# A change to a kernel

A Trainium2 kernel in Tile. Each change is traced through the code before it is run; then its result is given, and at the end why.

## The inputs

From the reference program:

~~~python
D_MODEL = 1024
BATCH = 1
SEQ = 512
DEPTH = 2
GRID_W = 64
CTX_LEN = 256
N_BRANCH = 4
BRANCH_W = 512
HY_CH = 512
HY_ORDER = 2
HY_BANDS = 16
HY_EMB = 1 + 2 * HY_BANDS
HY_FFN = 64
HY_MIN_DECAY = 3.07
HY_MAX_DECAY = 15.35
GA_HEADS = 4
GA_KV = 2
GA_HD = 128
ML_HEADS = 4
ML_HD = 128
ML_CHUNK = 64
ML_GATES = 2 * 2 * ML_HEADS
WA_HEADS = 8
WA_KV = 2
WA_HD = 64
WINDOW = 128
Q_BLOCK = 128
ROPE_BASE = 10000.0
D_FF = 4 * D_MODEL
EPS = 1e-6
NEG_INF = -1e30
HY_COLS = 3 * HY_CH
GA_COLS = (GA_HEADS + 2 * GA_KV) * GA_HD
ML_COLS = 4 * ML_HEADS * ML_HD + ML_GATES
WA_COLS = (WA_HEADS + 2 * WA_KV) * WA_HD
GATE_COLS = N_BRANCH * D_MODEL
N_IN = HY_COLS + GA_COLS + ML_COLS + WA_COLS + GATE_COLS
kernel_name = "hybrid_parallel_gated_diffusion_block"
_first_inputs = setup_inputs
_narrow_inputs = setup_inputs
~~~

The reference program's inputs, by name, type and shape:

~~~text
x: float32 [1, 512, 1024]
c: float32 [1, 1024]
ctx: float32 [1, 256, 1024]
c_ctx: float32 [1024]
w_mod: float32 [2, 1024, 6144]
b_mod: float32 [2, 6144]
ln1_g: float32 [2, 1024]
ln2_g: float32 [2, 1024]
w_in: float32 [2, 1024, 9488]
hy_conv_w: float32 [2, 3, 1536]
hy_conv_b: float32 [2, 1536]
hy_pe_w1: float32 [2, 33, 64]
hy_pe_b1: float32 [2, 64]
hy_freq: float32 [2, 2, 64]
hy_pe_w2: float32 [2, 64, 64]
hy_pe_b2: float32 [2, 64]
hy_pe_w3: float32 [2, 64, 2048]
hy_decay: float32 [2, 2048]
hy_skip: float32 [2, 2, 512]
ga_q_g: float32 [2, 128]
ga_k_g: float32 [2, 128]
ml_conv_w: float32 [2, 3, 1024]
ml_conv_b: float32 [2, 1024]
ml_gate_b: float32 [2, 16]
ml_norm_g: float32 [2, 512]
wa_sink: float32 [2, 8]
w_up: float32 [2, 4, 512, 1024]
w_out: float32 [2, 1024, 1024]
mlp_w1: float32 [2, 1024, 4096]
mlp_b1: float32 [2, 4096]
mlp_w2: float32 [2, 4096, 1024]
mlp_b2: float32 [2, 1024]
final_g: float32 [1024]
~~~

## The kernel

This version passes the check below. Parts that the changes do not touch are left out, as marked.

~~~python
import itertools
import math
from collections import deque
from contextlib import ExitStack
import numpy as np
import concourse.bass as bass
import concourse.tile as tile
from concourse import mybir
from concourse._compat import with_exitstack
F32 = mybir.dt.float32
F32R = mybir.dt.float32r
I32 = mybir.dt.int32
AF = mybir.ActivationFunctionType
ALU = mybir.AluOpType
AX = mybir.AxisListType
PSUM = bass.MemoryType.PSUM
DRAM = bass.MemoryType.DRAM
P = 128
D = 1024
KD = D // P
SEQ = 512
CTX = 256
TOT = SEQ + CTX
DEPTH = 2
EPS = 1e-6
NEG = -1e30
HY0, GA0, ML0, WA0, GT0 = 0, 1536, 2560, 4624, 5392
LAT = (0, SEQ)
CTXS = (SEQ, CTX)
NT, NS = 17, 8
LEAD = 7.0
PACE = {"hy0": 6, "hy1": 0}
WT = {"wa1": 4.0, "wa2": 1.2, "waq": 6.0, "wak": 3.0, "gap": 5.0, "gaq": 2.0, "ga1": 4.0, "ga2": 1.4, "gas": 6.0,
     "mla": 5.0, "mlb": 3.5, "mlc": 1.7, "mld": 4.0, "mlh": 5.0, "ml1": 1.0, "ml2": 5.0, "ml3": 2.5, "hy1": 3.0, "hy2": 1.6, "hy3": 4.5, "hy4": 5.0, "hy5": 3.0,
     "sp1": 3.0, "sp2": 2.5, "sp3": 1.2, "sp4": 0.5, "eager": 1, "hold": 0.5, "lr": 7.0, "ns": 2.5, "nm": 3.0}
MAGIC = 12582912.0
class Unit:
    def __init__(self, lab, body, pre=None, kind=None, end=False, after=0.0):
        self.lab, self.body, self.pre, self.kind, self.end, self.after = lab, body, pre, kind, end, after
        self.loaded = False
VROWS = [
# ... lines 42 to 45 left out
def host_constants():
# ... lines 47 to 50 left out
    c["mask_w"] = np.where(np.abs(s - rel) <= P, 0.0, NEG).astype(f4)
    pos = np.arange(SEQ)
    row, col = (pos // 64).astype(f4), (pos % 64).astype(f4)
    for nm, hd in (("ga", 128), ("wa", 64)):
        q = hd // 4
        inv = (np.float32(10000.0) ** (-np.arange(q, dtype=f4) / f4(q))).astype(f4)
        cos, sin = np.zeros((P, SEQ), f4), np.zeros((P, SEQ), f4)
        for p in range(P):
            d = p % hd
# ... lines 60 to 63 left out
    for n in (SEQ, CTX):
        N = 2 * n
# ... lines 66 to 87 left out
def hybrid_block(ctx: ExitStack, tc: tile.TileContext, I, C, out, dbg=None, stop=None):
    nc = tc.nc
    dbg = dbg or {}
    cp = ctx.enter_context(tc.tile_pool(name="const", bufs=1))
    hp = ctx.enter_context(tc.tile_pool(name="hpool", bufs=1))
    rp = ctx.enter_context(tc.tile_pool(name="raw", bufs=4))
    wp = ctx.enter_context(tc.tile_pool(name="wsplit", bufs=6))
    sp = ctx.enter_context(tc.tile_pool(name="slots", bufs=1))
    tp = ctx.enter_context(tc.tile_pool(name="tiny", bufs=18))
    pp = ctx.enter_context(tc.tile_pool(name="psum", bufs=1, space=PSUM))
    dp = ctx.enter_context(tc.tile_pool(name="scratch", bufs=1, space=DRAM))
    cnt, ph, clk, last, busy = [0], ["pre"], [0.0], [None], [False]
    def uid(s):
        cnt[0] += 1
        return f"{ph[0]}__{s}_{cnt[0]}"
    def slot(dt=F32, name="s"):
        return sp.tile([P, TOT], dt, tag="t", name=uid(name), bufs=NT)
    def big(dt=F32, name="s"):
        return sp.tile([P, 1024], dt, tag="s", name=uid(name), bufs=NS)
    def tiny(w, name="t"):
        return tp.tile([P, w], F32, tag=f"t{w}", name=uid(name))
    def p2():
        return pp.tile([P, 1024], F32, tag="p2", name=uid("p2"), bufs=2)
    def p1():
        return pp.tile([P, 512], F32, tag="p1", name=uid("p1"), bufs=2)
    def pf1():
        return pp.tile([P, 512], F32, tag="m", name=uid("m"), bufs=2)
    def yslot():
        return sp.tile([P, TOT], F32R, tag="y", name=uid("y"), bufs=8)
    def fslot(name):
        return sp.tile([P, TOT], F32, tag="y", name=uid(name), bufs=8)
    def gslot():
        return sp.tile([P, TOT], F32, tag="g", name=uid("g"), bufs=4)
    def acc_tile(segs, filler=False):
        if filler:
            return [(t0, n, pf1()[:, :n]) for t0, n in segs]
        w, t = span(segs), p2()
        return [(w.start, w.stop - w.start, t[:, w])]
    def dram(shape, name):
        return dp.tile(shape, F32, tag=name, name=name)
    def dump(name, ap, dst=None):
        if name in dbg:
            nc.sync.dma_start(dbg[name] if dst is None else dst(dbg[name]), ap)
    def const(name, shape, src=None, dt=F32, eng=None):
        t = cp.tile(shape, dt, tag=name, name=name)
        if src is not None:
            (eng or nc.sync).dma_start(t, src)
        return t
    def ts(o, i, a, b, op0, op1=None, eng=None):
        if op1 is None:
            (eng or nc.vector).tensor_scalar(o, i, a, None, op0)
        else:
            (eng or nc.vector).tensor_scalar(o, i, a, b, op0, op1)
    def tt(o, a, b, op, eng=None):
        (eng or nc.vector).tensor_tensor(o, a, b, op)
    def stt(o, a, s, b, op0, op1):
        nc.vector.scalar_tensor_tensor(o, a, s, b, op0, op1)
    def act(o, i, f, bias=0.0, scale=1.0, accum=None):
        if accum is None:
            nc.scalar.activation(o, i, f, bias=bias, scale=scale)
        else:
            nc.scalar.activation(o, i, f, bias=bias, scale=scale, accum_out=accum)
    def low(H, L, src, heng=None, leng=None):
        if heng is nc.vector:
            nc.vector.tensor_copy(H, src)
        else:
            nc.scalar.copy(H, src)
        tt(L, src, H.bitcast(F32), ALU.subtract, eng=leng)
    def after(ins, prev):
        if prev is not None:
            tc.add_manual_dep(ins.ins, prev.ins.name, mybir.DependencyInfo(
                mybir.DependencyClass.NoSync, mybir.DependencyReason.DATA), reason="order")
    def in_order(ins, cost):
        after(ins, last[0])
        last[0] = ins
        clk[0] += cost
    def mm(ps, a, b, start, stop_, pos=None):
        n = int(np.prod(ps.shape[1:]))
        if a.dtype == F32R:
            cost = n * (0.43e-3 if n >= 256 else 1.7e-3)
        else:
            cost = max(n * 1.7e-3, 0.214)
        if pos is None:
            in_order(nc.tensor.matmul(ps, lhsT=a, rhs=b, start=start, stop=stop_), cost)
        else:
            in_order(nc.tensor.matmul(ps, lhsT=a, rhs=b, start=start, stop=stop_, tile_position=pos),
                     cost * ps.shape[0] / P)
    def mm3(ps, a, b, start, stop_):
        mm(ps, a[0], b[0], start, False)
        mm(ps, a[0], b[1], False, False)
        mm(ps, a[1], b[0], False, stop_)
    def tr(o, i):
        n = i.partition_size() if hasattr(i, "partition_size") else i.shape[0]
        in_order(nc.tensor.transpose(o, i, ident[:n, :n]), 0.109)
# ... lines 182 to 193 left out
    accd = dram([KD, P, TOT], "accd")
    rowd = [dram([8, 776], f"rowd{l}") for l in range(DEPTH)]
    spec = {}
    for l, n in ((0, SEQ), (0, CTX), (1, SEQ)):
        spec[l, n] = dram([2, 4, n // P, 2, P, P], f"spec{l}_{n}")
    vbase, r0 = {}, 0
    for nm, cnt_ in VROWS:
# ... lines 201 to 203 left out
    EARLY = 56
    def load_vectors(l):
        vt = cp.tile([P, 256], F32, tag=f"vec{l}", name=f"vec{l}")
        raw = []
        def loads(early, eng):
            if not raw:
                raw.extend([slot(name="vraw"), slot(name="vraw")])
                nc.gpsimd.memset(raw[1][:, :P], 0.0)
            for nm, k in VROWS:
# ... lines 213 to 220 left out
                o = 0
                while o < k:
                    m = min(k - o, P - (b + o) % P)
                    ins = eng.dma_start(raw[(b + o) // P][(b + o) % P : (b + o) % P + m, :P], src[o : o + m, :])
                    if not early:
                        after(ins, newest[0])
                    o += m
        def turn(early):
            ps = p1()
            if early:
                tr(ps[:, 0:EARLY], raw[0][0:EARLY, :P])
                nc.vector.tensor_copy(vt[:, 0:EARLY], ps[:, 0:EARLY])
                return
            for j in range(2):
                tr(ps[:, j * P : (j + 1) * P], raw[j][:, :P])
            nc.vector.tensor_copy(vt[:, EARLY:256], ps[:, EARLY:256])
        return vt, loads, turn
    def vcol(vt, nm, i=0):
        b = vbase[nm] + i
        return vt[:, b : b + 1]
    def rawtile():
        return rp.tile([P, 512], F32, tag="raw", name=uid("raw"))
    def whalf():
        return [wp.tile([P, 512], F32R, tag=f"w{x}", name=uid(f"w{x}")).rearrange("p (k n) -> p k n", k=4) for x in "HL"]
    newest = [None]
    def load(src):
        raw = rawtile().rearrange("p (k n) -> p k n", k=4)
        if callable(src):
            src(raw)
        else:
            newest[0] = nc.sync.dma_start(raw, src.rearrange("(k p) n -> p k n", p=P))
        H, L = whalf()
        low(H, L, raw, leng=nc.gpsimd)
        return H, L
    def wcols(src, x):
        return src[512 * x : 512 * x + 512]
    def proj(ps, halves, mov):
        last_ = len(halves) - 1
        for x, half in enumerate(halves):
            if half is None:
                continue
            H, L = half
            for t0, n, ap in ps:
                for a, c in [(t0, n)] if n <= 512 else [(t0, 512), (t0 + 512, n - 512)]:
                    for k in range(4):
                        bH, bL = mov(4 * x + k)
                        mm3(ap[:, a - t0 : a - t0 + c], (H[:, k, :], L[:, k, :]), (bH[:, a : a + c], bL[:, a : a + c]),
                            x == 0 and k == 0, x == last_ and k == 3)
                    yield 0.0
    def now(g):
        for lat in g:
            clk[0] += lat or 0.0
    def span(segs):
        a = min(s[0] for s in segs)
        b = max(s[0] + s[1] for s in segs)
        return slice(a, b)
    def rsqrt_cols(o, src, n, scale=1.0):
        a, y, t = tiny(8, "ra"), tiny(8, "ry"), tiny(8, "rt")
        A, Y, T = a[:, :n], y[:, :n], t[:, :n]
        ts(A, src, scale, EPS, ALU.mult, ALU.add)
        ts(Y.bitcast(I32), A.bitcast(I32), -0.5, float(0x5F3759DF), ALU.mult, ALU.add)
        ts(A, A, -0.5, None, ALU.mult)
        for i in range(3):
            tt(T, Y, Y, ALU.mult)
            tt(T, T, A, ALU.mult)
            stt(o if i == 2 else Y, T, 1.5, Y, ALU.add, ALU.mult)
    def bcast_cols(ps, cols, n):
        for j in range(n):
            mm(ps[:, j * P : (j + 1) * P], cols[:, j : j + 1].to_broadcast([P, P]), ident, True, True)
# ... lines 290 to 294 left out
    def silu_c():
        act(cc[0:16, 128:256], cc[0:16, :P], AF.Silu)
    def turn_c():
        pcc = p1()
        tr(pcc[:, 0:16], cc[0:16, 128:256])
        nc.vector.tensor_copy(scp[:, :, 0:2], pcc[:, 0:16].rearrange("p (v k) -> p k v", v=2))
    sinks = [const(f"sink{l}", [P, 16]) for l in range(DEPTH)]
    for l in range(DEPTH):
        nc.sync.dma_start(sinks[l][:, 0:8], I["wa_sink"][l : l + 1, :].partition_broadcast(P))
    modT = [const(f"modT{l}", [P, 48, 2]) for l in range(DEPTH)]
    def mod_finish(l, vt, j, ev):
        pm = pf1()
        for b in range(4):
            tr(pm[:, b * P : (b + 1) * P], ev[:, b * P : (b + 1) * P])
        bb = vbase["b_mod"] + 4 * j
        s4 = tiny(8, "s4").rearrange("p (b v) -> p b v", b=4)
        nc.vector.tensor_reduce(s4, pm.rearrange("p (b g v) -> p b v g", b=4, g=4)[:, :, 0:2, :], AX.X, ALU.add)
        tt(modT[l][:, 4 * j : 4 * j + 4, :], s4, vt[:, bb : bb + 4].unsqueeze(2).to_broadcast([P, 4, 2]), ALU.add)
    def mod_block(l, vt, j):
        S = {}
        def pre(b, x):
            def f():
                S[b, x] = rawtile().rearrange("p (k n) -> p k n", k=4)
                c0 = j * 512 + b * P
                nc.sync.dma_start(S[b, x], I["w_mod"][l][512 * x : 512 * x + 512, c0 : c0 + P].rearrange("(k p) n -> p k n", p=P))
            return f
        def body(b, x):
            if x == 0:
                S["ps"] = pf1()
                if b == 0:
                    S["ev"] = gslot()
            ps, rv = S["ps"], S.pop((b, x))
            for g in range(4):
                mm(ps[32 * g : 32 * g + 32, 0:P], scp[:, 4 * x + g, :], rv[:, g, :], x == 0, x == 1, pos=(0, 32 * g))
            if x:
                nc.scalar.copy(S["ev"][:, b * P : (b + 1) * P], ps[:, 0:P])
            return
            yield
        def finish():
            mod_finish(l, vt, j, S["ev"])
            return
            yield
# ... lines 337 to 339 left out
    def mod_scale(l, vt, which, gname):
        t = cp.tile([P, KD, 2], F32, tag=f"msc{l}{which}", name=f"msc{l}_{which}")
        g = vt[:, vbase[gname] : vbase[gname] + KD].unsqueeze(2).to_broadcast([P, KD, 2])
        stt(t, modT[l][:, which * 8 : which * 8 + 8, :], 1.0, g, ALU.add, ALU.mult)
        return t
    def rms_stat(xs, segs, got, by_seg=False):
        w = span(segs)
        a = slot(name="ssq")
        if by_seg:
            order = [(k, slice(t0, t0 + n)) for t0, n in segs for k in range(KD)]
        else:
            order = [(k, w) for k in range(KD - 1)] + [(KD - 1, slice(t0, t0 + n)) for t0, n in segs]
        for k, q in order:
            if k == 0:
                act(a[:, q], xs[0][:, q], AF.Square)
            else:
                s2 = slot(name="sq")
                act(s2[:, q], xs[k][:, q], AF.Square)
                tt(a[:, q], a[:, q], s2[:, q], ALU.add, eng=nc.gpsimd if k % 3 == 0 and not by_seg else None)
        yield 8.0
        ps, pb, r = p1(), p2(), tiny(8, "r")
        for t0, n in segs:
            for j in range(t0 // P, (t0 + n) // P):
                mm(ps[:, j : j + 1], a[:, j * P : (j + 1) * P], inv_d, True, True)
            js = slice(t0 // P, (t0 + n) // P)
            rsqrt_cols(r[:, js], ps[:, js], js.stop - js.start)
        yield WT["ns"]
        bcast_cols(pb, r, w.stop // P)
        got.append(pb)
    def norm_mod(xs, segs, pb, sc, sh, hH, hL):
        w = span(segs)
        pc = slot(name="rs")
        tail = {}
        def turn(e, ins):
            after(ins, tail.get(e))
            tail[e] = ins
        A, V, G = nc.scalar, nc.vector, nc.gpsimd
        for x in range(2):
            for t0, n in segs:
                q, v = slice(t0, t0 + n), 0 if t0 == 0 else 1
                ks = range(4 * x, 4 * x + 4)
                T = {}
                col = lambda m, k: m[:, k, v : v + 1]
                for k in ks:
                    T[k] = slot(name="nt")
                def first(k):
                    if k % 4 == 3:
                        turn("P", G.tensor_tensor(T[k][:, q], xs[k][:, q], pc[:, q], ALU.mult))
                    else:
                        turn("V", V.scalar_tensor_tensor(T[k][:, q], xs[k][:, q], col(sc, k), pb[:, q], ALU.mult, ALU.mult))
                def second(k):
                    t, H, L = T[k][:, q], hH[:, k, q], hL[:, k, q]
                    if k % 4 == 3:
                        turn("A", A.activation(t, t, AF.Identity, bias=col(sh, k), scale=col(sc, k)))
                        turn("A", A.copy(H, t))
                        turn("P", G.tensor_tensor(L, t, H.bitcast(F32), ALU.subtract))
                    else:
                        turn("A", A.activation(H, t, AF.Identity, bias=col(sh, k)))
                        turn("V", V.scalar_tensor_tensor(L, t, col(sh, k), H.bitcast(F32), ALU.add, ALU.subtract))
                if x == 0:
                    turn("A", A.copy(pc[:, q], pb[:, q]))
                first(4 * x + 3)
                first(4 * x)
                first(4 * x + 1)
                second(4 * x)
                first(4 * x + 2)
                second(4 * x + 1)
                second(4 * x + 2)
                second(4 * x + 3)
        yield WT["nm"]
    def conv3(u, ps, w0, w1, w2, b):
        cuts = []
        for t0, n, ap in ps:
            cuts += [(t0, n, ap)] if n <= 512 else [(t0, 512, ap[:, :512]), (t0 + 512, n - 512, ap[:, 512:])]
        for t0, n, ap in cuts:
            e = t0 + n
            act(u[:, t0:e], ap, AF.Identity, bias=b, scale=w1)
            stt(u[:, t0 + 1 : e], ap[:, : n - 1], w0, u[:, t0 + 1 : e], ALU.mult, ALU.add)
            stt(u[:, t0 : e - 1], ap[:, 1:], w2, u[:, t0 : e - 1], ALU.mult, ALU.add)
    rs_t, ntn = {}, {}
    def sine(o, src, b, fr, n):
        a, r = fslot(name="sa"), fslot(name="sr")
        A, R = a[0:64, :n], r[0:64, :n]
        ts(A, src, b, fr, ALU.add, ALU.mult)
        ts(R, A, 1.0 / (2 * math.pi), MAGIC, ALU.mult, ALU.add)
        ts(R, R, MAGIC, None, ALU.subtract)
        c1 = 6.28125
        c2 = float(np.float32(2 * math.pi - c1))
        stt(A, R, -c1, A, ALU.mult, ALU.add)
        stt(A, R, -c2, A, ALU.mult, ALU.add)
        ts(A, A, 3.1415925, -3.1415925, ALU.min, ALU.max)
        return nc.scalar.activation(o, A, AF.Sin, bias=0.0, scale=1.0)
    def filter_hidden(l, n, eng):
        zt, mw = fslot(name="zt"), fslot(name="mw")
        eng.dma_start(zt[0:33, :n], C[f"zt{n}"])
        eng.dma_start(mw[0:33, 0:64], I["hy_pe_w1"][l])
        eng.dma_start(mw[0:64, 64:128], I["hy_pe_w2"][l])
        cols = tiny(8, "fcol")
        for j, src in enumerate((I["hy_pe_b1"][l], I["hy_pe_b2"][l], I["hy_freq"][l, 0], I["hy_freq"][l, 1])):
            eng.dma_start(cols[0:64, j : j + 1], src.rearrange("(p o) -> p o", o=1))
        yield 5.0
        ps = pf1()
        mm(ps[0:64, :n], mw[0:33, 0:64], zt[0:33, :n], True, True)
        h1 = fslot(name="h1")
        sine(h1[0:64, :n], ps[0:64, :n], cols[0:64, 0:1], cols[0:64, 2:3], n)
        yield 6.0
        ps = pf1()
        mm(ps[0:64, :n], mw[0:64, 64:128], h1[0:64, :n], True, True)
        h2, h2s = fslot(name="h2"), yslot()
        sine(h2[0:64, :n], ps[0:64, :n], cols[0:64, 1:2], cols[0:64, 3:4], n)
        sines[l, n] = nc.scalar.copy(h2s[0:64, :n], h2[0:64, :n])
        tt(h2s[64:128, :n], h2[0:64, :n], h2s[0:64, :n].bitcast(F32), ALU.subtract)
        hidden[l, n] = h2s
        yield 8.0
    hidden, sines = {}, {}
    def spectrum_inputs(l, n):
        kt = n // P
        tabs = []
        for nm in ("fc", "fs"):
            t = big(name=nm)
            tv = t[:, : kt * n // 2].rearrange("p (k n) -> p k n", k=kt)
            nc.sync.dma_start(tv, C[f"{nm}{n}"].rearrange("(k p) n -> p k n", p=P))
            tabs.append(tv)
        rs = rs_t[l, n] = const(f"rs{l}_{n}", [P, 8])
        if n not in ntn:
            ntn[n] = const(f"ntn{n}", [P, n // P], C[f"ntn{n}"])
        def fetch(o, hf):
            dec, w3 = fslot(name="dec"), fslot(name="w3")
            for d in range(2):
                c0 = (o * 2 + d) * 512 + hf * 256
                dst = slice(d * 256, d * 256 + 256)
                nc.sync.dma_start(dec[:, dst], I["hy_decay"][l : l + 1, c0 : c0 + 256].partition_broadcast(P))
                for x in range(2):
                    nc.sync.dma_start(w3[64 * x : 64 * x + 64, dst], I["hy_pe_w3"][l][:, c0 : c0 + 256])
            return dec, w3
        parts = [(o, hf) for o in range(2) for hf in range(2)]
        return tabs, rs, parts, fetch, fetch(*parts[0])
    def filter_spectrum(l, n, inputs):
        kt, nb = n // P, n // 256
        h2, sd = hidden[l, n], spec[l, n]
        tabs, rs, parts, fetch, ahead = inputs
        for i, (o, hf) in enumerate(parts):
            dec, w3 = ahead
            ins = nc.scalar.activation(dec[:, :512], dec[:, :512], AF.Abs, bias=0.0, scale=1.0)
            if i == 0:
                after(ins, sines[l, n])
            wHH, wL = yslot(), yslot()
            nc.scalar.copy(wHH[:, :512], w3[:, :512])
# ... lines 488 to 518 left out
                            mm(pe[:, par * 256 : par * 256 + 256], tabs[ri][:, k, b * P : (b + 1) * P],
                               abs_[k // 2][:, (k % 2) * 512 + ri * 256 : (k % 2) * 512 + ri * 256 + 256], k == ks[0], k == ks[-1])
                    od, kk = fslot(name="od"), fslot(name="kk")
                    nc.scalar.copy(od[:, :256], pe[:, 256:512])
                    tt(kk[:, 0:256], pe[:, 0:256], od[:, :256], ALU.add)
                    tt(kk[:, 256:512], pe[:, 0:256], od[:, :256], ALU.subtract)
                    for m in range(2):
                        nc.sync.dma_start(sd[o, hf * 2 : hf * 2 + 2, m * nb + b, ri, :, :].rearrange("c p n -> p c n"),
                                          kk[:, m * 256 : m * 256 + 256].rearrange("p (c n) -> p c n", c=2))
                    if (ri * nb + b) % 2:
                        yield WT["sp3"]
            tt(acc[:, 0:256], acc[:, 0:256], acc[:, 256:512], ALU.add)
            pc = pf1()
            for c in range(2):
                mm(pc[:, c : c + 1], acc[:, c * P : (c + 1) * P], ones, True, True)
            r0 = o * 4 + hf * 2
            rsqrt_cols(rs[:, r0 : r0 + 2], pc[:, 0:2], 2)
            yield WT["sp4"]
    def filters(l, ns):
        for n in ns:
            wait = filter_hidden(l, n, nc.scalar if l == 0 and n == SEQ else nc.sync)
            next(wait)
            yield 0.0
            inputs = spectrum_inputs(l, n)
            yield 9.0
            yield from wait
            yield from filter_spectrum(l, n, inputs)
    def hview(hH, hL):
        return lambda k: (hH[:, k, :], hL[:, k, :])
    def intake(l, specs, mov):
        def weights(col, segs, permute, use):
            w = I["w_in"][l][:, col : col + P]
            return [load((lambda raw, x=x: permute(raw, x)) if permute else wcols(w, x)) for x in range(2)]
        while busy[0]:
            yield 0.4
        busy[0] = True
        ahead = weights(*specs[0])
        yield LEAD
        for i, (col, segs, permute, use) in enumerate(specs):
            W = ahead
            if i + 1 < len(specs):
                ahead = weights(*specs[i + 1])
            ps = acc_tile(segs)
            yield from proj(ps, W, mov)
            use(ps)
        busy[0] = False
    def evac(dst, ps, f=None):
        for t0, n, ap in ps:
            (f or nc.scalar.copy)(dst[:, t0 : t0 + n], ap)
    def tokens_major(v, segs):
        dst = p2()
        for t0, n in segs:
            for j in range(t0 // P, (t0 + n) // P):
                tr(dst[:, j * P : (j + 1) * P], v[:, j * P : (j + 1) * P])
        return dst
    def window_branch(l, vt, mov, segs, ymk, late):
# ... lines 575 to 580 left out
        def rope(ps, sg):
            s, sw = slot(name="wr"), slot(name="wsw")
            evac(s, ps)
            if LAT in sg:
                for b in range(8):
                    o = (b ^ 1) * 16
                    nc.sync.dma_start(sw[b * 16 : b * 16 + 16, 0:512], s[o : o + 16, 0:512])
            return s, sw
        def rope2(s, sw, sg):
            q = span(sg)
            if LAT in sg:
                tt(sw[:, 0:512], sw[:, 0:512], sin[:, 0:512], ALU.mult, eng=nc.gpsimd)
                tt(s[:, 0:512], s[:, 0:512], cos[:, 0:512], ALU.mult)
                tt(s[:, 0:512], s[:, 0:512], sw[:, 0:512], ALU.add)
            return s
        half = lambda r: slice(64 * r, 64 * r + 64)
        def stack_q(s, sg):
            q = span(sg)
            X = [slot(F32R, "wqX") for _ in range(2)]
            for r in range(2):
                a, b = half(r), half(1 - r)
                nc.scalar.copy(X[r][a, q], s[a, q])
                tt(X[r][b, q], s[a, q], X[r][a, q].bitcast(F32), ALU.subtract)
            return X
        def stack_k(s):
            HH, L = [slot(F32R, "wkH") for _ in range(2)], slot(F32R, "wkL")
            for r in range(2):
                a, b = half(r), half(1 - r)
                nc.scalar.copy(HH[r][a, :TOT], s[a, :TOT])
                nc.vector.tensor_copy(HH[r][b, :TOT], s[a, :TOT])
                tt(L[a, :TOT], s[a, :TOT], HH[r][a, :TOT].bitcast(F32), ALU.subtract)
            return HH, L
        full = [LAT, CTXS]
        nblk = 6 if CTXS in segs else 4
        K, Q, Y, PY = {}, {}, {}, {}
        def query(j):
            def perm(raw, x):
                for r in range(2):
                    c0 = WA0 + (j + 4 * r) * 64
                    nc.sync.dma_start(raw[:, :, r * 64 : r * 64 + 64],
                                      wcols(I["w_in"][l][:, c0 : c0 + 64], x).rearrange("(k p) n -> p k n", p=P))
            def use(ps):
                Q[j] = rope(ps, segs)
            return 0, segs, perm, use
        def use_k(ps):
            K[0] = rope(ps, full)
        vs = slot(name="vT")
        yield from intake(l, [(WA0 + 640, full, None, lambda ps: evac(vs, ps)), (WA0 + 512, full, None, use_k), query(0)], mov)
        ts(sink[:, 8:16], sink[:, 0:8], 8.0, None, ALU.mult)
        late()
        pt = tokens_major(vs, full)
        V = slot(name="wV")
# ... lines 633 to 639 left out
        def next_query(j):
            yield from intake(l, [query(j)], mov)
            yield WT["waq"]
            Q[j] = stack_q(rope2(*Q[j], segs), segs)
        def step(j, i, r):
                    X = Q[j][r]
# ... lines 646 to 649 left out
                    if i < 4:
                        k0, k1 = max(0, (i - 1) * P), min(SEQ, (i + 2) * P)
                    else:
                        k0, k1 = 0, 0
# ... lines 654 to 661 left out
                    else:
                        c0 = 0
                    mm(ss[:, c0 : c0 + 256], X[:, tq], kHH[r][:, SEQ:TOT], True, False)
                    mm(ss[:, c0 : c0 + 256], X[rr, tq], kL[rr, SEQ:TOT], False, True)
                    st = tiny(8, "wst")
                    pr = slot(name="wp")
# ... lines 668 to 691 left out
                    PT = slot(name="wpt")
# ... lines 693 to 696 left out
                    yield WT["wa2"]
                    if i == 0 and r == 0:
                        Y[j] = ymk(j)
                    if r == 0:
# ... lines 701 to 715 left out
    def global_branch(l, vt, mov, segs, ymk):
# ... lines 717 to 721 left out
        def take(ps, nm, lat=True):
            s, sq, sw = slot(name="gr"), slot(name="gsq"), slot(name="gsw")
            evac(s, ps, lambda d, a: act(d, a, AF.Identity, scale=vcol(vt, nm)))
            if lat:
                for b in range(4):
                    o = (b ^ 1) * 32
                    nc.sync.dma_start(sw[b * 32 : b * 32 + 32, 0:512], s[o : o + 32, 0:512])
            evac(sq, ps, lambda d, a: act(d, a, AF.Square))
            return s, sq, sw
        def prep(s, sq, sw, sg, normed):
# ... lines 732 to 751 left out
            H, L = slot(F32R, "gqH"), slot(F32R, "gqL")
# ... lines 753 to 755 left out
        K, Q, Y = {}, {}, {}
        def key(kv):
            def use_k(ps):
                K[kv] = take(ps, "ga_k_g")
            def use_v(ps):
                V = slot(name="vT")
                evac(V, ps)
                K[kv] += (V,)
            return [(GA0 + 512 + kv * P, full, None, use_k), (GA0 + 768 + kv * P, full, None, use_v)]
        def query(h):
            def use(ps):
                Q[h] = take(ps, "ga_q_g")
            return GA0 + h * P, segs, None, use
        def rows(kv, h):
            yield from intake(l, (key(kv) if kv is not None else []) + [query(h)], mov)
            if kv is not None:
                s, sq, sw, v = K[kv]
                pt = tokens_major(v, full)
                V = slot(name="gV")
                nc.vector.tensor_copy(V[:, :TOT], pt[:, :TOT])
                kH, kL, _ = yield from prep(s, sq, sw, full, True)
                K[kv] = kH, kL, V
            else:
                yield WT["gaq"]
            Q[h] = yield from prep(*Q[h], segs, False)
        def step(h, i):
# ... lines 782 to 802 left out
            PT = big(name="gpt")
# ... lines 804 to 823 left out
    def mlstm_branch(l, vt, mov, segs, ymk):
# ... lines 825 to 828 left out
        raw = rawtile()
        nc.sync.dma_start(raw[:, :128].rearrange("p (k n) -> p k n", k=KD),
                          I["w_in"][l][:, ML0 + 2048 : ML0 + 2064].rearrange("(k p) n -> p k n", p=P))
        W = []
        for x in range(2):
            H, L = (t.rearrange("p k n -> p (k n)") for t in whalf())
# ... lines 835 to 846 left out
        G = slot(name="mG")
        evac(G, pg, lambda d, a: ts(d, a, gb[:, 0:1], None, ALU.add))
        def silu_conv(ps, ci, sg):
            u, o = slot(name="mu"), slot(name="mq")
            conv3(u, ps, vcol(vt, "ml_conv_w", ci), vcol(vt, "ml_conv_w", 8 + ci),
                  vcol(vt, "ml_conv_w", 16 + ci), vcol(vt, "ml_conv_b", ci))
            q = span(sg)
            th = slot(name="mth")
            act(th[:, q], u[:, q], AF.Tanh, scale=0.5)
            stt(o[:, q], th[:, q], 1.0, u[:, q], ALU.add, ALU.mult)
            return o
# ... lines 858 to 860 left out
        S = {}
        def head(h):
            T = {}
            def use(nm, f):
                def g(ps):
                    T[nm] = f(ps)
                return g
            def take_v(ps):
                v = slot(name="vT")
                evac(v, ps)
                return v
# ... lines 872 to 877 left out
            V = big(name="mV")
# ... lines 879 to 883 left out
        def columns():
# ... lines 885 to 898 left out
            B, A, M = slot(name="mB"), slot(name="mA"), slot(name="mM")
# ... lines 900 to 921 left out
            R = big(name="mR")
# ... lines 923 to 941 left out
        def mix(h):
# ... lines 943 to 962 left out
            for d in range(2):
                cidx = 32 * d + h
                MB, MD = big(name="MB"), slot(name="MD")
# ... lines 966 to 1065 left out
    def hyena_branch(l, vt, mov, segs, ymk, near_end):
        tabs = {}
        for n in (SEQ, CTX) if CTXS in segs else (SEQ,):
            kt, nb = n // 256, n // P
            fw = [big(name="dft") for _ in range(2)] if n == SEQ else None
            t = big(name="dft") if n == CTX else None
            tv = []
            for j, nm in enumerate(("ap", "am", "tp", "tm")):
                k = kt if j < 2 else nb
                c = n if j < 2 else n // 2
                if n == SEQ:
                    b_ = big(name="dft") if j >= 2 else fw[j]
                    v = b_.rearrange("p (k n) -> p k n", k=k)
# ... lines 1079 to 1084 left out
        U = {}
        def inputs(ct):
            U[ct] = [slot(name="hu") for _ in range(3)]
            def spec_(g):
                ci = g * 4 + ct
                return (HY0 + ci * P, segs, None,
                        lambda ps: conv3(U[ct][g], ps, vcol(vt, "hy_conv_w", ci), vcol(vt, "hy_conv_w", 12 + ci),
                                         vcol(vt, "hy_conv_w", 24 + ci), vcol(vt, "hy_conv_b", ci)))
            yield from intake(l, [spec_(g) for g in range(3)], mov)
        def conv(ct, o, t0, n):
# ... lines 1095 to 1097 left out
            tv = tabs[n]
            kk = big(name="spec")
            kv_ = kk[:, : nb * 256].rearrange("p (b r c) -> p b r c", b=nb, r=2)
            nc.sync.dma_start(kk[:, : nb * 256].rearrange("p (b c) -> p b c", c=P),
                              spec[l, n][o, ct].rearrange("b r p c -> p (b r) c"))
            if ct == 3 and o and t0 == segs[-1][0]:
                near_end()
            pm = slot(name="pm")
            a, b_ = y[:, t0 : t0 + half], y[:, t0 + half : t0 + n][:, ::-1]
# ... lines 1107 to 1115 left out
            X = big(name="X")
# ... lines 1117 to 1145 left out
            stt(yf[:, :n], y[:, q], vcol(vt, "hy_skip", o * 4 + ct), yf[:, :n], ALU.mult, ALU.add)
            tt(y[:, q], yf[:, :n], u[1 + o][:, q], ALU.mult, eng=None if ct == 3 and o else nc.gpsimd)
        def mix(ct):
            for o in range(2):
                yield from pipe([conv(ct, o, t0, n) for t0, n in segs])
                if ct < 3 or o == 0:
                    yield WT["hy4"]
            ymk(ct)(None, U[ct][0], nc.gpsimd if ct < 3 else None)
        done = set()
        def lane(cts):
            for ct in cts:
                while len(U.get(ct, ())) < 4:
                    yield 0.3
                yield from mix(ct)
                done.add(ct)
        def feed():
            for ct in range(1, 4):
                while ct == 3 and 0 not in done:
                    yield 0.3
                yield from inputs(ct)
                yield WT["hy5"]
                U[ct].append(None)
# ... lines 1168 to 1176 left out
    def ymaker(l, n, segs):
        yd = dram([4, 2, P, TOT], f"yd{l}_{n}")
        w = span(segs)
        def mk(j):
            H, L = slot(F32R, "yH"), slot(F32R, "yL")
            def put(seg=None, src=None, leng=None):
                if src is not None:
                    q = w if seg is None else slice(seg[0], seg[0] + seg[1])
                    src = src[:, w] if seg is None else src[:, : seg[1]]
                    low(H[:, q], L[:, q], src, leng=leng)
                if seg is None and n == 0 and j == 3:
                    kept[l] = [H, L]
                    dump(f"ya{l}", H[:, w].bitcast(F32), lambda d: d[j][:, w])
                elif seg is None:
                    for x, t in enumerate((H, L)):
                        nc.sync.dma_start(yd[j, x][:, w], t[:, w].bitcast(F32))
                    dump(f"y{'abcd'[n]}{l}", H[:, w].bitcast(F32), lambda d: d[j][:, w])
            return put
        return yd, mk
    def gate_units(l, n, m, mov, segs, put, after=0.0):
        W, T = {}, {}
        src = I["w_in"][l][:, GT0 + n * D + m * P : GT0 + n * D + (m + 1) * P]
        def pre(x):
            def f():
                W[x] = load(wcols(src, x))
            return f
        def body(x):
            if x == 0:
                T["ps"] = acc_tile(segs, True)
            yield from proj(T["ps"], [None] * x + [W.pop(x)] + [None] * (1 - x), mov)
            if x:
                put(T["ps"])
        return [Unit(f"gt{l}", body(x), pre(x), "w", end=x == 1, after=after) for x in range(2)]
    def pipe(gens, depth=2):
        it, live, more = iter(gens), [], True
        while True:
            while more and len(live) < depth:
                g = next(it, None)
                if g is None:
                    more = False
                else:
                    live.append([g, clk[0]])
            if not live:
                return
            e = next((e for e in live if e[1] <= clk[0] + 1e-6), None)
# ... lines 1222 to 1231 left out
    def prefetch():
        for q, kind in ((jobs, "w"), (mods, "r")):
            n = 1 if cur[0] is not None and cur[0].kind == kind else 0
            for u in itertools.islice(q, 6):
                if u.pre is None:
                    continue
                if n >= 2 or not u.loaded and u.after > clk[0] + 1e-6:
                    break
                if not u.loaded:
                    ph[0] = u.lab
                    u.pre()
                    u.loaded, u.after = True, clk[0] + (LEAD if kind == "w" else WT["lr"])
                n += 1
    def queues():
        if cur[2] is not None:
            return [cur[2]] if cur[2] else []
        return [q for q in (side, mods, jobs) if q]
    def next_fill():
        if cur[0] is not None:
            return cur[1]
        return min([q[0].after for q in queues()] + [1e9])
    def fill_step():
        mine, t = ph[0], clk[0] + 1e-6
        if cur[0] is None:
            prefetch()
            ph[0] = mine
            q = next((q for q in queues() if q[0].after <= t and (q[0].loaded or not q[0].pre)), None)
            if q is None or q is jobs and cur[2] is None and side and side[0].after <= t + WT["hold"]:
                return False
            cur[0], cur[1] = q.popleft(), 0.0
# ... lines 1262 to 1272 left out
        return True
    def run(lab, gen, pace=0):
        ready, i = clk[0], 0
        while True:
            if ready <= clk[0] + 1e-6:
                if WT["eager"] and cur[0] is None and cur[2] is None and side and side[0].after <= clk[0]:
                    fill_step()
                ph[0] = lab
                try:
                    ready = next(gen) + clk[0]
                except StopIteration:
                    return
                i += 1
                if pace and i % pace == 0:
                    fill_step()
            elif not fill_step():
                clk[0] = min(ready, max(next_fill(), clk[0] + 0.05))
    def drain():
        while cur[0] is not None or jobs or side or mods:
            if not fill_step():
                clk[0] = max(next_fill(), clk[0] + 0.05)
    def side_steps(lab, g):
        def one(u):
            lat = next(g, None)
            if lat is not None:
                side.appendleft(Unit(lab, None, end=True, after=clk[0] + lat))
                side[0].body = one(side[0])
            return
            yield
        u = Unit(lab, None, end=True)
        u.body = one(u)
        side.append(u)
    def up_weights(l, n, m):
        src = I["w_up"][l, n][:, m * P : (m + 1) * P]
        def perm(raw):
            for r in range(2):
                nc.sync.dma_start(raw[64 * r : 64 * r + 64],
                                  src[256 * r : 256 * r + 256, :].rearrange("(k p) n -> p k n", p=64))
        return load(perm if n == 3 else src)
    def y_load(yd, w, tile_, nt=4):
        ys = []
        for j in range(nt):
            t = [tile_() for _ in range(2)]
            for x in range(2):
                nc.sync.dma_start(t[x][:, w].bitcast(F32), yd[j, x][:, w])
            ys.append(t)
        return ys
    def merge_units(l, n, mov, segs, yd, gd=None, first=False):
        w = span(segs)
        T = {}
        after = clk[0] + 6.0
        def tanh_to(m):
            def put(ps):
                T["g", m] = gslot()
                evac(T["g", m], ps, lambda d, a: act(d, a, AF.Tanh, scale=0.5))
            return put
        def pre(m):
            def f():
                if m == 0:
                    T["y"] = y_load(yd, w, yslot)
                T["w", m] = up_weights(l, n, m)
                if gd is not None:
                    sg = gslot()
                    nc.sync.dma_start(sg[:, w], gd[m][:, w])
                    act(sg[:, w], sg[:, w], AF.Tanh, scale=0.5)
                    T["g", m] = sg
                if not first:
                    T["a", m] = gslot()
                    nc.sync.dma_start(T["a", m][:, w], accd[m][:, w])
            return f
        def body(m):
            pu = acc_tile(segs, True)
            yield from proj(pu, [T.pop(("w", m))], lambda k: T["y"][k])
            sg = T.pop(("g", m))
            for t0, c, ap in pu:
                stt(sg[:, t0 : t0 + c], sg[:, t0 : t0 + c], 1.0, ap, ALU.add, ALU.mult)
            if not first:
                ac = T.pop(("a", m))
                tt(ac[:, w], sg[:, w], ac[:, w], ALU.add, eng=nc.gpsimd)
                sg = ac
            nc.sync.dma_start(accd[m][:, w], sg[:, w])
# ... lines 1354 to 1359 left out
    def last_merge(l, n, gd, segs, yd, out_):
# ... lines 1361 to 1365 left out
        def part(ps, W, ks):
            for t0, c, ap in ps:
                for a, b in [(t0, c)] if c <= 512 else [(t0, 512), (t0 + 512, c - 512)]:
                    for k in ks:
                        mm3(ap[:, a - t0 : a - t0 + b], (W[0][:, k, :], W[1][:, k, :]),
                            tuple(y[:, a : a + b] for y in ys[k]), k == 0, k == 3)
                    yield 0.0
        head = []
        for m in range(KD):
# ... lines 1375 to 1391 left out
            H, L = yslot(), big(F32R, "mL")
            low(H[:, w], L[:, w], ac[:, w])
            out_.append((H, L))
    def residual(x, ps, g, k):
        for t0, n, ap in ps:
            for a, b, v in ((0, SEQ, 0), (SEQ, TOT, 1)):
                a, b = max(a, t0), min(b, t0 + n)
                if a < b:
                    stt(x[:, a:b], ap[:, a - t0 : b - t0], g[:, k, v : v + 1], x[:, a:b], ALU.mult, ALU.add)
    def out_proj(l, mov, segs):
        xs = []
        w = span(segs)
        for k in range(KD):
            x = slot(name="x")
            nc.sync.dma_start(x[:, w], xd[k][:, w])
            W = [load(wcols(I["w_out"][l][:, k * P : (k + 1) * P], h)) for h in range(2)]
            ps = acc_tile(segs)
            now(proj(ps, W, lambda i: mov[i]))
            residual(x, ps, modT[l][:, 16:24, :], k)
            xs.append(x)
            if k == KD - 2:
                prefetch()
                ph[0] = f"out{l}"
        return xs
    def mlp(l, vt, xs, mov, segs, near_end):
        w = span(segs)
        g2 = modT[l][:, 40:48, :]
        gb = const(f"g2b{l}", [P, 16])
        gbv = gb.rearrange("p (k v) -> p k v", v=2)
        tt(gbv, g2, vt[:, vbase["mlp_b2"] : vbase["mlp_b2"] + KD].unsqueeze(2).to_broadcast([P, KD, 2]), ALU.mult)
        def up(c):
            a = []
            for j in range(4):
                f = c * 4 + j
                ps = acc_tile(segs)
                W = [load(wcols(I["mlp_w1"][l][:, f * P : (f + 1) * P], h)) for h in range(2)]
                yield from proj(ps, W, mov)
                r, q = slot(name="mr"), slot(name="mq")
                evac(r, ps, lambda d, a: act(d, a, AF.Relu, bias=vcol(vt, "mlp_b1", f)))
                tt(q[:, w], r[:, w], r[:, w], ALU.mult, eng=nc.gpsimd)
                H, L = yslot(), big(F32R, "aL")
                low(H[:, w], L[:, w], q[:, w])
                a.append((H, L))
            return a
        def down(c, a):
            for m in range(KD):
                if c == 7 and m == 6:
                    near_end()
                ps = acc_tile(segs)
                W = load(I["mlp_w2"][l][c * 512 : (c + 1) * 512, m * P : (m + 1) * P])
                yield from proj(ps, [W], lambda k: a[k])
                if c == 0:
                    for t0, n in segs:
                        v = 0 if t0 == 0 else 1
                        q = slice(t0, t0 + n)
                        ts(xs[m][:, q], xs[m][:, q], gbv[:, m, v : v + 1], None, ALU.add)
                residual(xs[m], ps, g2, m)
        prev = None
        for c in range(8):
            a = yield from up(c)
            if prev is not None:
                yield from down(c - 1, prev)
            prev = a
        yield from down(7, prev)
    full = [LAT, CTXS]
    vts = {}
    xs = [slot(name="x") for _ in range(KD)]
    toks, pbs = [], []
    silu_c()
    side_steps("spec0", filters(0, (SEQ, CTX)))
    fill_step()
    for j in range(6):
# ... lines 1464 to 1470 left out
    stage = [hp.tile([P, KD * TOT], F32, tag=t, name=uid("stage")).rearrange("p (u n) -> p u n", n=512) for t in ("hH", "hL")]
# ... lines 1472 to 1487 left out
    def turn_x():
        for pr in range(3):
            yield max(0.0, 9.0 + 3.0 * pr - clk[0])
            for half in range(2):
                ps = p2()
                for kk in range(4):
                    k = half * 4 + kk
                    for j in range(2):
                        tr(ps[:, kk * 256 + j * P : kk * 256 + (j + 1) * P], toks[2 * pr + j][:, k * P : (k + 1) * P])
                for kk in range(4):
                    (nc.scalar.copy if kk % 2 else nc.vector.tensor_copy)(
                        xs[half * 4 + kk][:, pr * 256 : pr * 256 + 256], ps[:, kk * 256 : kk * 256 + 256])
    def stat_x():
        yield from turn_x()
        yield from rms_stat(xs, full, pbs, by_seg=True)
    def early_mod():
        turn_c()
        yield max(0.0, 22.0 - clk[0])
        vturn(True)
        for j in range(4):
            yield max(0.0, 23.0 + 5.9 * j - clk[0])
            ps = pf1()
            for k in range(KD):
                g = k % 4
                mm(ps[32 * g : 32 * g + 32, :], scp[:, k, :], early[8 * j + k], k < 4, k >= 4, pos=(0, 32 * g))
            ev = gslot()
            nc.scalar.copy(ev[:, 0:512], ps)
            yield 1.0
            mod_finish(0, vts[0], j, ev)
    def spill(xs, w):
        for k in range(KD):
            after(nc.sync.dma_start(xd[k][:, w], xs[k][:, w]), newest[0])
    def mod_units(l, js):
        blocks = [mod_block(l, vts[l], j) for j in js]
        us = list(blocks[0][0])
        for a, b in zip(blocks, blocks[1:] + [None]):
            if b is not None:
                us += b[0]
            us.append(a[1])
        return us
    run("mod0", pipe([stat_x(), early_mod()]))
    for l in range(DEPTH):
        segs = full if l < DEPTH - 1 else [LAT]
        w = span(segs)
        vt = vts[l]
        if l:
            side_steps(f"spec{l}", filters(l, (SEQ,)))
        sc1 = mod_scale(l, vt, 1, "ln1_g")
        hH = hp.tile([P, KD, TOT], F32R, tag="hH", name=uid("hH"))
        hL = hp.tile([P, KD, TOT], F32R, tag="hL", name=uid("hL"))
        if l:
            run(f"norm{l}", rms_stat(xs, full, pbs))
        run(f"norm{l}", norm_mod(xs, full, pbs[-1], sc1, modT[l][:, 0:8, :], hH, hL))
        if l + 1 < DEPTH:
            vts[l + 1], vloads, vturn1 = load_vectors(l + 1)
        mov = hview(hH, hL)
        for k in range(KD):
            if f"h{l}" in dbg:
                dump(f"h{l}", hH[:, k, :].bitcast(F32), lambda d, k=k: d[k])
        def late():
            spill(xs, w)
            if l == 0:
                vloads0(False, nc.sync)
        gd = {n: dram([KD, P, TOT], f"gate{l}_{n}") for n in (2, 0)}
        def store_to(n, m):
            def put(ps):
                sg = gslot()
                evac(sg, ps)
                nc.sync.dma_start(gd[n][m][:, w], sg[:, w])
            return put
        if l == 0:
            mods.extend(mod_units(l, range(4, 12)))
        for n in (2, 0):
            for m in range(KD):
                jobs.extend(gate_units(l, n, m, mov, segs, store_to(n, m)))
        yds = {}
        for n, lab, branch in ((3, "wa", window_branch), (1, "ga", global_branch), (2, "ml", mlstm_branch),
# ... lines 1565 to 1567 left out
            if n == 3:
                extra = [late]
            elif n == 0:
                merge = last_merge(l, 0, gd[0], segs, yds[0], res)
                extra = [lambda: next(merge)]
            run(f"{lab}{l}", branch(l, vt, mov, segs, mk, *extra), pace=PACE.get(f"{lab}{l}", 0))
            if n == 3 and l == 0:
                vturn(False)
            if n == 2 and l == 0:
                vloads(True, nc.sync)
                vloads(False, nc.sync)
            if n == 0 and l == 0:
                vturn1(True)
                vturn1(False)
            while n == 3 and side:
                if not fill_step():
                    clk[0] = max(next_fill(), clk[0] + 0.05)
            if n:
                jobs.extend(merge_units(l, n, mov, segs, yds[n], gd.get(n), first=n == 3))
        drain()
        sc2 = mod_scale(l, vt, 4, "ln2_g")
        run(f"mg0x{l}", merge)
        ts(modT[l][:, 16:24, :], modT[l][:, 16:24, :], 0.5, None, ALU.mult)
        ph[0] = f"out{l}"
        if l + 1 < DEPTH:
            mods.extend(mod_units(l + 1, range(4)))
        xs = out_proj(l, res, segs)
        for k in range(KD):
            dump(f"xm{l}", xs[k][:, w], lambda d, k=k: d[k][:, w])
        hH = hp.tile([P, KD, TOT], F32R, tag="hH", name=uid("hH"))
        hL = hp.tile([P, KD, TOT], F32R, tag="hL", name=uid("hL"))
        run(f"nrm2x{l}", rms_stat(xs, segs, pbs))
        run(f"nrm2x{l}", norm_mod(xs, segs, pbs[-1], sc2, modT[l][:, 24:32, :], hH, hL))
        def next_mods():
            mine = ph[0]
            if l + 1 < DEPTH:
                drain()
                mods.extend(mod_units(l + 1, range(4, 12)))
                prefetch()
            ph[0] = mine
        run(f"mlp{l}", mlp(l, vt, xs, hview(hH, hL), segs, next_mods), pace=10)
        for k in range(KD):
            dump(f"xo{l}", xs[k][:, w], lambda d, k=k: d[k][:, w])
    ph[0] = "fin"
    fg = slot(name="fg")
    nc.sync.dma_start(fg[0:8, :P], I["final_g"].rearrange("(k p) -> k p", p=P))
    pf = p1()
    tr(pf[:, 0:8], fg[0:8, :P])
    fgc = tiny(8, "fgc")
    nc.vector.tensor_copy(fgc, pf[:, 0:8])
    run("fin", rms_stat(xs, [LAT], pbs))
    pb = pbs[-1]
    for k in range(KD):
        stt(xs[k][:, :SEQ], xs[k][:, :SEQ], fgc[:, k : k + 1], pb[:, :SEQ], ALU.mult, ALU.mult)
    for j in range(4):
        ps = p2()
        for k in range(KD):
            tr(ps[:, k * P : (k + 1) * P], xs[k][:, j * P : (j + 1) * P])
        o = big(name="o")
        if j % 2:
            nc.scalar.copy(o, ps)
        else:
            nc.vector.tensor_copy(o, ps)
        nc.sync.dma_start(out[0][j * P : (j + 1) * P, :], o)
_INS = ["x", "c", "ctx", "c_ctx", "w_mod", "b_mod", "ln1_g", "ln2_g", "w_in", "hy_conv_w", "hy_conv_b",
# ... lines 1633 to 1635 left out
def kernel(**inputs):
# ... lines 1637 to 1640 left out
    def add(dst, name, key, a):
        a = np.ascontiguousarray(a)
        arrays[key] = a
        dst[name] = nc.dram_tensor(key, a.shape, mybir.dt.from_np(a.dtype), kind="ExternalInput").ap()
# ... lines 1645 to 1648 left out
    out = nc.dram_tensor("out_0_dram", (1, SEQ, D), F32, kind="ExternalOutput").ap()
# ... lines 1650 to 1654 left out
~~~

## The check

Each version is built for the chip and then run in the instruction-level simulator with its race detector on. The run must end, and the outputs must be finite and agree with the reference within bounds. A version can fail by a data race, a semaphore race, a deadlock, NaN or inf, wrong values, a read of memory that it has not written, or a refusal by the build. The simulator fills memory that was never written with NaN and refuses most reads of bytes that still belong to an earlier tile. Tile gives a tile its slot at its first write; tiles of one tag take their slots in the order in which the code first writes them, while other ready work may be reordered; a deadlock over slots is found when the kernel is built. The race detector takes semaphore waits and drains, with what follows from them, as order. Queue order serves between TensorE's matmuls and transposes, except in the row-tile case below; on another engine it does not order a compute instruction's write after an earlier compute instruction's read, whatever the distance. It also counts as data races, when nothing orders them, two engines on one PSUM bank and 32-partition quadrant, reads included; two matmuls from different row tiles of one tiling mode into one bank and quadrant; and two Pool instructions in which different Q7 cores both read or both write the same 16 partitions, the cores being counted from each operand's start partition. A wait on an engine's compute instruction covers its earlier compute instructions. Most reads of SBUF or PSUM bytes last written under another tensor's name are refused, padding included.

## Change 1, to the kernel above

~~~diff
--- before.py
+++ after.py
@@ -451,7 +451,7 @@
         tt(h2s[64:128, :n], h2[0:64, :n], h2s[0:64, :n].bitcast(F32), ALU.subtract)
         hidden[l, n] = h2s
         yield 8.0
-    hidden, sines = {}, {}
+    hidden, sines, begun = {}, {}, set()
     def spectrum_inputs(l, n):
         kt = n // P
         tabs = []
@@ -539,6 +539,10 @@
             wait = filter_hidden(l, n, nc.scalar if l == 0 and n == SEQ else nc.sync)
             next(wait)
             yield 0.0
+            if l:
+                yield from wait
+                while l not in begun:
+                    yield 0.5
             inputs = spectrum_inputs(l, n)
             yield 9.0
             yield from wait
@@ -1435,8 +1439,8 @@
             return a
         def down(c, a):
             for m in range(KD):
-                if c == 7 and m == 6:
-                    near_end()
+                if c == 7 and m in (1, 6):
+                    near_end(m == 6)
                 ps = acc_tile(segs)
                 W = load(I["mlp_w2"][l][c * 512 : (c + 1) * 512, m * P : (m + 1) * P])
                 yield from proj(ps, [W], lambda k: a[k])
@@ -1530,11 +1534,10 @@
         segs = full if l < DEPTH - 1 else [LAT]
         w = span(segs)
         vt = vts[l]
-        if l:
-            side_steps(f"spec{l}", filters(l, (SEQ,)))
         sc1 = mod_scale(l, vt, 1, "ln1_g")
         hH = hp.tile([P, KD, TOT], F32R, tag="hH", name=uid("hH"))
         hL = hp.tile([P, KD, TOT], F32R, tag="hL", name=uid("hL"))
+        begun.add(l)
         if l:
             run(f"norm{l}", rms_stat(xs, full, pbs))
         run(f"norm{l}", norm_mod(xs, full, pbs[-1], sc1, modT[l][:, 0:8, :], hH, hL))
@@ -1598,14 +1601,16 @@
         hL = hp.tile([P, KD, TOT], F32R, tag="hL", name=uid("hL"))
         run(f"nrm2x{l}", rms_stat(xs, segs, pbs))
         run(f"nrm2x{l}", norm_mod(xs, segs, pbs[-1], sc2, modT[l][:, 24:32, :], hH, hL))
-        def next_mods():
+        def next_layer(late):
             mine = ph[0]
-            if l + 1 < DEPTH:
+            if l + 1 < DEPTH and not late:
                 drain()
+                side_steps(f"spec{l + 1}", filters(l + 1, (SEQ,)))
+            elif l + 1 < DEPTH:
                 mods.extend(mod_units(l + 1, range(4, 12)))
                 prefetch()
             ph[0] = mine
-        run(f"mlp{l}", mlp(l, vt, xs, hview(hH, hL), segs, next_mods), pace=10)
+        run(f"mlp{l}", mlp(l, vt, xs, hview(hH, hL), segs, next_layer), pace=10)
         for k in range(KD):
             dump(f"xo{l}", xs[k][:, w], lambda d, k=k: d[k][:, w])
     ph[0] = "fin"
~~~

### Trace

1. Hunks in order.
 - Hunk 1: adds a Python set `begun` beside `hidden, sines`. No device memory.
 - Hunk 2: in `filters`, for `l` nonzero, runs `wait` to its end and then polls `begun` before `spectrum_inputs`. This moves the sine chain (tag "y", 8 slots; tag "m", 2 PSUM tiles; `tiny(8)`) ahead of the tables (tag "s", 8 slots).
 - Hunk 3: `down` calls `near_end` at c=7 for m=1 and m=6, with a flag.
 - Hunk 4: removes layer 1's `side_steps` and adds `begun.add(l)` after the `hH`/`hL` tile calls.
 - Hunk 5: `next_mods` becomes `next_layer(late)`. At m=1 it does `drain()` and `side_steps("spec1", ...)`; at m=6 it does `mods.extend` and `prefetch()`.

2. Python names. `begun` is bound in `hybrid_block` before `filters` is first advanced. In `filters(l, ns)` the tested `l` is the parameter, so the generator made at layer 0 with `l + 1` tests 1. `near_end(m == 6)` reaches `next_layer(late)`, which takes one argument. Hyena's `near_end()` is a different parameter, fed by `lambda: next(merge)`. In layer 1, `l + 1 < DEPTH` is false on both branches, so nothing happens. Names close.

3. Generator trips for l=1. `next(wait)` allocates `zt`, `mw` and `cols` and issues DMAs; its 5.0 is discarded. After `yield 0.0`, `yield from wait` resumes at the first `mm`, yields 6.0, does the second half, yields 8.0 and ends. The poll follows, then `spectrum_inputs`, `yield 9.0`, and the second `yield from wait` on a finished generator, which yields nothing. Does the lost 5.0 delay matter? It is only the emission clock: the matmul reads `mw` and `zt`, written by `eng.dma_start`, and Tile puts the wait on those DMAs. TensorE may stall there; no stale bytes are read.

4. Can the poll hang the trace? `drain()` loops `while cur[0] is not None or jobs or side or mods`, so a side unit waiting for `begun` would keep it spinning. At m=1 the order is `drain()` and then `side_steps(...)`, so the drain ends with no spec1 queued. At m=6 the drain is gone. After the MLP the printed code runs dumps, `mod_scale` and the two `hp.tile` calls, then `begun.add(1)`. The next loops that need an empty `side` are `while n == 3 and side` and layer 1's `drain()`, both later. In `run`, each poll returns 0.5 and the clock advances. `fill_step` is partly left out, but its printed head picks side units by `after`. The poll ends.

5. Is layer 0's side queue empty at m=1 beforehand? Layer 0's spec generator has `l` = 0, so `if l:` skips the poll, and `while n == 3 and side` exhausted it long before. `drain()` terminates.

6. Tag "y" during the last MLP rows. `up(c)` makes four `yslot` tiles per c. At c=7 four hold `a(7)`, live through `down(7)`. The other four held `a(6)`, last read by the matmuls of `down(6)`, which the mlp loop emits before `down(7, prev)`. Up to four slots are therefore available to the filter.
 - `zt` takes the first and `mw` the second.
 - In `sine`, `sa` and `sr` are first written next: third and fourth.
 - `h1` is first written by the Sin activation. By then `zt`'s only reader, the first matmul, has run, since `sa` came from its PSUM result. `h1` takes that slot.
 - The second matmul reads `mw` and `h1`. The second `sa`, `sr` reuse the first pair, whose last reader is the Sin that wrote `h1`.
 - `h2` and `h2s` take the slots of `mw` and `h1`, released by the second matmul.
 Peak is three beside `a(7)`, total 7 of 8. Is there a cycle? Every awaited release comes from an instruction earlier in the `in_order` TensorE chain or earlier in the sine chain; none waits for the remaining `down(7)` matmuls. It closes without needing `a(7)`.

7. The sync queue: the `zt` load waits for a `down(6)` matmul, and loads for m=1 onwards follow it. Do those matmuls need a load queued behind it? Their weights came from `load(...)` in `down(6)`, emitted earlier. No circle.

8. Tag "s". `up` makes four `big(F32R, "aL")` per c, so during c=7 only the four from c=6 are free. `spectrum_inputs` takes two for `fc` and `fs`, but after `begun.add(1)`, when `down(7)` has been emitted in full. The tables therefore arrive at about the old point. `dec` and `w3` are in tag "y", where `h2s` then holds one slot and `a(7)` is on its way out. Parts of `filter_spectrum` are left out; its own slot use is unchanged.

9. PSUM tag "m", two tiles. Each hidden step allocates one `pf1()`, fills it and emits its only reader, `ts(A, src, b, fr, ...)`, in the same step. `mod_block` may hold `S["ps"]` between x=0 and x=1. That makes one held and one cycling; `down` itself uses `p2`. The order of first writes on TensorE is fixed by `after(ins, last[0])`. Bank conflicts: live tiles have their own banks, and Tile orders reader against reuse.

10. Removing the drain at m=6. Who relied on it? `mod_scale(1, vt, 1, ...)` reads `modT[1][:, 8:16]` and the norm reads `[:, 0:8]`, written by blocks j=0..3. Those were queued by `mods.extend(mod_units(l + 1, range(4)))` before `out_proj`, and the m=1 drain finishes them, one call earlier than before. Blocks 4..11 write columns 16 to 47, first read after layer 1's own `drain()`. At m=6 `cur[0]` may be a side unit in principle, but `prefetch` only counts it when its kind matches. `vts[1]`, needed by `mod_finish`, was filled by `vturn1` after hyena in layer 0. Closed.

11. Raw and gate slots. `prefetch` stops at `n >= 2`, so at most two of four "raw" tiles are held per queue, and `jobs` is empty after the m=1 drain. The `load` in `down` has a slot left, and its raw is released by its own `low`. "g" tiles: one `ev` per block, as blocks finish.

12. `sines[1, 512]` is read in `filter_spectrum` as `after(ins, sines[l, n])`. It is set in the second half of the hidden chain, which step 3 completes before the spectrum. `hidden[l, n]` likewise. The edge is ScalarE behind an earlier ScalarE copy, so it points backwards.

13. Neighbours. The moved chain puts `tensor_scalar` and `scalar_tensor_tensor` from PSUM or SBUF on VectorE, at partitions 0 to 63, among `residual` work. The Trainium skill says the drain after a VectorE op does not make a same-engine read-after-write safe; Tile generates these semaphores, and `A` and `R` are tracked tiles. Sin now runs during `down(7)`: the skill says a load is placed before an activation whose set is not active, so values hold. No new GpSimd compute is added to the MLP by this move.

14. The spectrum now starts about 9 after `begun` instead of after the sine delays, so it overlaps the norm earlier. The norm holds `p1`, `p2` and tag "t"; the printed spectrum lines use "y", "s" and "m". Data passing through `spec[1, 512]` is still complete before hyena by `while n == 3 and side`. `tiny(8)` has 18 buffers: `cols` holds one while `rsqrt_cols` takes three. No shortage appears.

15. Weighing. No certain fault was met. The riskiest new access is the sine chain's use of tag "y" beside the live `a(7)` tiles; it fits in the four slots that `yield from down(c - 1, prev)` has released. The possible endless drain is closed by `side_steps` standing after `drain()`. The forecast is a pass, with the left-out lines of `fill_step` and `filter_spectrum` as the remaining doubt.

Verdict before the run: it passes the check (chance of passing: 88 in 100).

### Result

The version passed the check.

## Why change 1 passed

A near version deadlocked:

~~~text
DeadlockException: Deadlock detected!
Tile mod1__raw_3114_17734 (needed by I-17735, InstDMACopy from kernel.py::319) is waiting for a slot of tag 'raw' of pool 'raw' (bufs=4); all of that tag's slots are held by mod1__raw_3066_17547, mod1__raw_3067_17549, mod1__raw_3094_17668, mod1__raw_3095_17675.
Tile spec1__sr_3061_17492 (needed by I-17494, InstTensorScalarPtr from kernel.py::140) is waiting for a slot of tag 'y' of pool 'slots' (bufs=8); all of that tag's slots are held by mlp0__y_2951_16776, mlp0__y_2962_16845, mlp0__y_2974_16921, mlp0__y_2985_16990, spec1__dec_3044_17393, spec1__mw_3040_17367, spec1__sa_3060_17491, spec1__w3_3045_17394.
[cut]
~~~

From that version to this one:

~~~diff
--- before.py
+++ after.py
@@ -452,5 +452,5 @@
         hidden[l, n] = h2s
         yield 8.0
-    hidden, sines = {}, {}
+    hidden, sines, begun = {}, {}, set()
     def spectrum_inputs(l, n):
         kt = n // P
@@ -540,4 +540,8 @@
             next(wait)
             yield 0.0
+            if l:
+                yield from wait
+                while l not in begun:
+                    yield 0.5
             inputs = spectrum_inputs(l, n)
             yield 9.0
@@ -1534,4 +1538,5 @@
         hH = hp.tile([P, KD, TOT], F32R, tag="hH", name=uid("hH"))
         hL = hp.tile([P, KD, TOT], F32R, tag="hL", name=uid("hL"))
+        begun.add(l)
         if l:
             run(f"norm{l}", rms_stat(xs, full, pbs))
~~~

The rule comes from the code and the message: tag "y" has 8 slots, and `in_order` chains TensorE instructions as the code emits them. During c=7, `a(7)` holds four, leaving four for spec1.

In the near version, `spectrum_inputs` calls `fetch(*parts[0])` before the sine chain, so `dec` and `w3` join `zt` and `mw`. `sa` then takes the slot `zt` freed, and nothing remains for `sr`. The message lists that set: four `mlp0__y`, `dec`, `mw`, `sa`, `w3`, with `spec1__sr` waiting. `dec` and `w3` wait for the spectrum, and `mw` for the second filter matmul, which needs `h1` and hence `sr`. The `a(7)` slots need `down(7)` matmuls, likely chained behind that filter matmul. The "raw" wait is likely the same jam seen from the weight loads.

Here the first `yield from wait` finishes the sines before any fetch: `zt`, `mw`, `sa`, `sr` fit in the four, then `h1`, `h2` and `h2s` reuse slots released by earlier instructions. `while l not in begun` holds `dec` and `w3` until `begun.add(l)`, when all of `down(7)` has been emitted. Without that poll, `h2s`, `dec` and `w3` could stand beside `a(7)`, seven in all (not run).

On a chip. No chip run of this version is shown, and a pass in the simulator leaves that open.

The trace in hindsight. Step 6 decided it, with step 8: four "y" slots for the sine chain beside `a(7)`, and `dec`/`w3` only after `begun.add(1)`. Both recount correctly and name the resource in the near message.

Step 11 is too strong: "at most two of four "raw" tiles are held per queue". `n >= 2` limits tiles prefetched and not yet traced. A `mod_block` slot stays held until its matmul runs, and the message shows four raw tiles labelled `mod1` held at once in the near version. The pass does not depend on that bound; the TensorE chain must keep moving.

Step 7 is off by one row. `side_steps` only appends a unit, and `down` calls `load` for m=1 before its next yield, so the loads traced after the `zt` load are those from m=2 onwards. The argument of the step is unchanged.

Steps 4, 8 and 14 lean on the left-out parts of `fill_step` and `filter_spectrum`; the run settles those doubts for slot deadlock and this build's schedule.

To carry over. When a side task is moved beside a phase holding half the slots of a shared tag, count its live tiles in order of first write, prefetched tiles included, and check that each release precedes the waiting write in the chained TensorE order.
